# A change to a kernel

A Trainium2 kernel in raw Bass. Each change is traced through the code before it is run; then its result is given, and at the end why.

## The inputs

From the reference program:

~~~python
D_MODEL = 1024
BATCH = 1
SEQ = 256
DEPTH = 2
CHUNK = 64
MIX_WIDTH = D_MODEL
N_MIXERS = 4
GROUP_WIDTH = MIX_WIDTH // N_MIXERS
POOL_WINDOWS = (2, 4, 8, 16)
POOL_GROUP = GROUP_WIDTH // len(POOL_WINDOWS)
SGU_HEADS = 4
SGU_BLOCK = 128
SGU_HEAD_DIM = GROUP_WIDTH // SGU_HEADS
LRU_BLOCKS = 4
LRU_BLOCK_DIM = GROUP_WIDTH // LRU_BLOCKS
CONV_WIDTH = 4
LRU_C = 8.0
HGRN_HEADS = 4
HGRN_HEAD_DIM = GROUP_WIDTH // HGRN_HEADS
N_IN_SLICES = 9
IN_WIDTH = N_IN_SLICES * GROUP_WIDTH
D_FF = 7 * D_MODEL // 2
N_EXPERTS = 8
TOP_K = 2
N_DENSE = (DEPTH + 1) // 2
N_MOE = DEPTH // 2
EPS = 1e-6
MIN_FORGET = 1e-30
kernel_name = 'hybrid_stream_block'
~~~

The reference program's inputs, by name, type and shape:

~~~text
x: float32 [1, 256, 1024]
c: float32 [1, 1024]
w_mod: float32 [2, 1024, 6144]
b_mod: float32 [2, 6144]
norm_mix: float32 [2, 1024]
norm_ffn: float32 [2, 1024]
norm_final: float32 [1024]
w_in: float32 [2, 1024, 2304]
w_out: float32 [2, 1024, 1024]
pool_w: float32 [2, 4, 64, 64]
pool_scale: float32 [2, 256]
pool_out_norm: float32 [2, 256]
sgu_ws: float32 [2, 4, 128, 128]
sgu_b: float32 [2, 4, 128]
sgu_out_norm: float32 [2, 256]
conv_w: float32 [2, 4, 256]
conv_b: float32 [2, 256]
lru_wa: float32 [2, 4, 64, 64]
lru_ba: float32 [2, 256]
lru_wx: float32 [2, 4, 64, 64]
lru_bx: float32 [2, 256]
lru_lambda: float32 [2, 256]
lru_out_norm: float32 [2, 256]
hgrn_gamma: float32 [2, 256]
hgrn_out_norm: float32 [2, 256]
ffn_w1: float32 [1, 1024, 3584]
ffn_w3: float32 [1, 1024, 3584]
ffn_w2: float32 [1, 3584, 1024]
router_w: float32 [1, 1024, 8]
router_b: float32 [1, 8]
moe_w1: float32 [1, 8, 1024, 3584]
moe_w3: float32 [1, 8, 1024, 3584]
moe_w2: float32 [1, 8, 3584, 1024]
~~~

## The kernel

This version passes the check below. Parts that the changes do not touch are left out, as marked.

~~~python
from contextlib import ExitStack
import concourse.bass as bass
from concourse import mybir
P = 128
D = 1024
KB = D // P
T = 256
TT = T // P
DEPTH = 2
G = 256
CB = G // P
HD = 64
# ... lines 13 to 16 left out
DFF = 7 * D // 2
W = 512
NJ = DFF // W
# ... lines 20 to 24 left out
C = 16
# ... lines 26 to 30 left out
RING = 6
# ... lines 32 to 48 left out
COLS = {n: i * G for i, n in enumerate(("pa", "pu", "pv", "px", "pg", "dq", "dfz", "di", "dg"))}
GROUPS = ("dfz", "di", "dq", "px", "pg", "pv", "pa", "pu", "dg")
# ... lines 51 to 58 left out
HIGHS = 3
assert UNITS % HIGHS == 0
QUARTERS = [u for j in range(NJ + 1) for u in
            ([(w, j, 2 * i + hb) for i in range(2) for w in ("w1", "w3") for hb in range(2)] if j < NJ else [])
            + ([("w2", j - 1, hb) for hb in range(HB)] if j else [])]
QUARTER = {u: m for m, u in enumerate(QUARTERS)}
PAIR = 2
# ... lines 66 to 71 left out
MOE_ORDER = []
# ... lines 73 to 83 left out
        self.sem, self.names = sem, names
        self.count = 0
        self.index = {n: i + 1 for i, n in enumerate(names)}
    def at(self, name, rep=0):
        return rep * len(self.names) + self.index[name]
# ... lines 89 to 99 left out
STEPS = {
# ... lines 101 to 135 left out
    "mix_t":
        ("dfz ws di dq kt px u0 u1 u2 u3 pg pv sc0 wa wx gram pa sc1 ssc aband pu apool ssa dg z o ssb ssd "
# ... lines 138 to 145 left out
        ("s").split(),
    "res_v":
        ("r0 r1 r2 r3 r4 r5 r6 r7").split(),
    "ffn_v":
# ... lines 150 to 155 stand in the diff
        ("h0 h1 a0 a1 a2 a3 a4 a5 a6").split(),
    "ffn_h":
        ("q").split(),
    "ffn_l":
        ("q").split(),
    "ffn_u":
# ... lines 162 to 236 left out
def hybrid_stream_block(nc, a, out):
    ctx = ExitStack()
    with ctx:
        def sb(name, shape, dt=F32):
            return ctx.enter_context(nc.sbuf_tensor(name, shape, dt))
        def sem(name):
            return ctx.enter_context(nc.semaphore(name))
        shared = ExitStack()
        ring = shared.enter_context(nc.sbuf_tensor("ring", [P, RING, KB * W], F32))
        shared.close()
        ring_low = sb("ring_low", [P, RING, KB * W], F32R)
        x = sb("x", [P, TT, D])
        shared = ExitStack()
        h_high = shared.enter_context(nc.sbuf_tensor("h_high", [P, KB, T], F32R))
# ... lines 251 to 257 left out
        ident, ones, head_ones, triu, lower, before, iota_f = (consts[:, i, :] for i in range(7))
# ... lines 259 to 276 left out
        low = ExitStack()
        shared = ExitStack()
        h_low = shared.enter_context(nc.sbuf_tensor("h_low", [P, KB, T], F32R))
        shared.enter_context(nc.sbuf_tensor("mod_acc_place", [P, 2, D], F32R))
        tmp_r = shared.enter_context(nc.sbuf_tensor("tmp_r", [P, 14, G * CB], F32R))
        at_high = shared.enter_context(nc.sbuf_tensor("at_high", [P, 2, W], F32R))
        shared.close()
        h_t = low.enter_context(nc.sbuf_tensor("h_t", [P, KB, T], F32))
        mod_acc = low.enter_context(nc.sbuf_tensor("mod_acc", [P, 2, D], F32))
# ... lines 286 to 291 stand in the diff
        blocks = low.enter_context(nc.sbuf_tensor("blocks", [P, 3, CB, P], F32))
        ws_t = low.enter_context(nc.sbuf_tensor("ws_t", [P, NH, P], F32))
        x_pad = low.enter_context(nc.sbuf_tensor("x_pad", [P, CB, CONV - 1 + T], F32))
        s_full = v_wide[:, :, :].rearrange("p t (h n) -> p t h n", h=NH)
        prow = tmp[0:NROWS, 0, 0:DEPTH * P].rearrange("p (l n) -> p l n", l=DEPTH)
        mod_row = tmp[0:1, 4:8, :]
        low.close()
        moe_mem = ExitStack()
        def mb(name, shape, dt=F32):
            return moe_mem.enter_context(nc.sbuf_tensor(name, shape, dt))
# ... lines 302 to 323 left out
        index = mb("index", [P, 2, 2, PAIR, 2 * PAIR], I32)
# ... lines 325 to 330 left out
        bank = [ctx.enter_context(nc.psum_tensor(f"bank{i}", [P, W], F32)) for i in range(8)]
        landed = [sem(f"landed_{i}") for i in range(RING)]
# ... lines 333 to 355 left out
        def steps(name):
            return Steps(sem(name), STEPS[name])
        pre_v, pre_a, pre_t = steps("pre_v"), steps("pre_a"), steps("pre_t")
        first_v, mod_v, mod_t, mod_e = steps("first_v"), steps("mod_v"), steps("mod_t"), steps("mod_e")
        first_t, first_a = steps("first_t"), steps("first_a")
        gate_t, gate_v = steps("gate_t"), steps("gate_v")
        norm_v, norm_a, norm_t = steps("norm_v"), steps("norm_a"), steps("norm_t")
        mix_v, mix_a, mix_t = steps("mix_v"), steps("mix_a"), steps("mix_t")
        tri_d, tri_e, tri_q = steps("tri_d"), steps("tri_e"), steps("tri_q")
        chain_v = steps("chain_v")
# ... lines 366 to 371 stand in the diff
        disp_v, choice_v = steps("disp_v"), steps("choice_v")
        split_a, split_v = steps("split_a"), steps("split_v")
        fill_b = steps("fill_b")
        again_v = steps("again_v")
        slot_v, slot_a, gather_t = steps("slot_v"), steps("slot_a"), steps("gather_t")
        moe_v, moe_a, moe_t = steps("moe_v"), steps("moe_a"), steps("moe_t")
        spread_t, spread_a = steps("spread_t"), steps("spread_a")
        index_t, index_v, row_v, pick_v = steps("index_t"), steps("index_v"), steps("row_v"), steps("pick_v")
        comb_v, comb_a, comb_t = steps("comb_v"), steps("comb_a"), steps("comb_t")
        fill_v, fill_a, sum_v = steps("fill_v"), steps("fill_a"), steps("sum_v")
        end_v, end_a, half_t = steps("end_v"), steps("end_a"), steps("half_t")
        last_v, last_a, last_t = steps("last_v"), steps("last_a"), steps("last_t")
        def done(eng, ins, s, name, rep=0):
            s.said(name)
            eng.wait_ge(s.sem, s.at(name, rep))
        def mark(ins, s, name):
            s.said(name)
# ... lines 389 to 403 left out
        def mod_summed(l, n, half=1):
# ... lines 405 to 432 left out
        for kind, j in FFN_ORDER:
# ... lines 434 to 440 left out
        NPRE = len(chunks)
        number = {key: n for n, (key, _, _) in enumerate(chunks)}
# ... lines 443 to 449 left out
        def arrived(eng, key):
            n = number[key]
            eng.wait_ge(landed[n % RING], 16 * (n // RING + 1))
        def moe_slot(u, i):
            return slot(NPRE + u * NCH + i)
        def moe_low(u, i):
            return ring_low[:, (NPRE + u * NCH + i) % RING, :]
        def moe_arrived(eng, q, g, u, i):
            n = NPRE + u * NCH + i
            turns = PAIR * NCH // RING
            eng.wait_ge(landed[n % RING], ((n // RING + 1) + turns * (q * (NE // PAIR) + g)) * 16)
        def unit_at(r, m):
# ... lines 462 to 467 stand in the diff
            kind, j, hb = u
            place = tensor[:, number[("ffn", kind, j)] % RING, :]
            if kind == "w2":
                return place.rearrange("p (o b n) -> p o b n", o=1, n=D)[:, :, hb, :]
            return place.rearrange("p (k n) -> p k n", n=W)[:, :, hb * P:(hb + 1) * P]
        def quarter_high(m):
            t = tmp_r[:, 6 + 2 * (m % HIGHS):8 + 2 * (m % HIGHS), :].rearrange("p a n -> p (a n)")
            if QUARTERS[m][0] == "w2":
                return t.rearrange("p (o n) -> p o n", o=1)
            return t.rearrange("p (k n) -> p k n", n=P)
        def gated_high(j):
            return tmp_r[:, 12:14, :] if j % 2 else at_high[:, :, :]
# ... lines 480 to 495 left out
        def _(eng):
            for n, (key, src, _) in enumerate(chunks):
# ... lines 498 to 506 left out
                if key == ("mod", 0, "sc1", 1):
                    eng.dma_start(dst[:, 0:KB // 2, :], src[:, 0:KB // 2, :]).then_inc(s_early, 16)
                    eng.dma_start(dst[:, KB // 2:, :], src[:, KB // 2:, :]).then_inc(landed[n % RING], 16)
                elif key == ("win", 0, WIN_ORDER[0]):
                    eng.dma_start(dst[:, :, 0:G], src[:, :, 0:G]).then_inc(s_dfz, 16)
                    eng.dma_start(dst[:, :, G:], src[:, :, G:]).then_inc(landed[n % RING], 16)
                else:
                    eng.dma_start(dst, src).then_inc(landed[n % RING], 16)
            most_tokens = []
            def load_pass(q):
                for c in range(NE * NCH):
# ... lines 518 to 527 left out
                    kind, j, half = MOE_ORDER[i]
                    we = a[f"moe_{kind}"][0, e]
                    place = slot(NPRE + c)
# ... lines 531 to 538 left out
                    eng.dma_start(dst, src).then_inc(landed[(NPRE + c) % RING], 16)
# ... lines 540 to 558 left out
        def _(eng):
# ... lines 560 to 656 left out
            eng.wait_ge(norm_t.sem, norm_t.at("t3", 3))
            for tt in range(TT):
                eng.wait_ge(split_a.sem, split_a.at(f"x{tt}"))
                done(eng, eng.tensor_tensor(xn_low[:, tt, :], xn[:, tt, :], xn_high[:, tt, :].bitcast(F32),
                                            ALU.subtract).then_inc(split_v.sem, 1), split_v, f"x{tt}")
# ... lines 662 to 703 left out
        def _(eng):
            mm = nc.tensor.matmul
            def row_sum_columns(l, part):
# ... lines 707 to 717 left out
                mark(ins.then_inc(mod_t.sem, 1), mod_t, "sum")
# ... lines 719 to 725 left out
            def first_sum(n, half):
# ... lines 727 to 729 left out
                mark(ins.then_inc(first_t.sem, 1), first_t, f"r{half}")
            def first_turn(n, half):
# ... lines 732 to 736 left out
                if half:
                    mark(ins.then_inc(mod_t.sem, 1), mod_t, "sum")
# ... lines 739 to 741 left out
            def row_sum_wide(l, which, b):
# ... lines 743 to 747 left out
                mark(ins.then_inc(gate_t.sem, 1), gate_t, "sum")
            def turn_xn(q):
                for tt in range(TT):
                    eng.wait_ge(norm_v.sem, norm_v.at(f"xn{tt}", q))
                    for b in range(4):
# ... lines 753 to 755 left out
                        if tt == TT - 1:
                            mark(ins.then_inc(norm_t.sem, 1), norm_t, f"t{b}")
# ... lines 758 to 760 left out
            def mixers(l):
                free = {"px": (mix_a, "sig"), "pg": (mix_v, "v"), "pv": (mix_a, "q"), "pa": (mix_a, "xp"),
                        "pu": (mix_a, "gate_c"), "dg": (mix_a, "gv1")}
                def project(name, halves=(0, 1), between=None):
                    b = bank[GROUPS.index(name) % 3]
                    c, off = COLS[name] // W, COLS[name] % W
                    if name == "dfz" and l == 0:
                        eng.wait_ge(s_dfz, 16)
                    elif halves[0] == 0:
                        arrived(eng, ("win", l, c))
                        if name in free:
                            s, reader = free[name]
                            eng.wait_ge(s.sem, s.at(reader, l))
                    w = wide(("win", l, c))
                    for i in halves:
                        for k in range(KB):
                            if name == "dfz" and i == 0:
                                h_made(2 * l, k)
                            if name in ("di", "pv", "pa"):
                                ins = mm(b[:, i * G:(i + 1) * G], h_t[:, k, i * P:(i + 1) * P], w[:, k, off:off + G],
                                         start=k == 0, stop=k == KB - 1)
                            else:
                                ins = mm(b[:, i * T:(i + 1) * T], w[:, k, off + i * P:off + (i + 1) * P], h_t[:, k, :],
                                         start=k == 0, stop=k == KB - 1)
                            if i == 1 and k == KB - 1:
# ... lines 786 to 791 stand in the diff
                    mark(ins.then_inc(mix_t.sem, 1), mix_t, name)
                project("dfz")
                eng.wait_ge(s_ws, 32 * (l + 1))
# ... lines 795 to 802 stand in the diff
                        ins = nc.tensor.transpose(bank[4][:, tt * G + i * P:tt * G + (i + 1) * P],
                                                  tmp[:, 4, i * T + tt * P:i * T + (tt + 1) * P], ident)
                mark(ins.then_inc(mix_t.sem, 1), mix_t, "kt")
                project("px")
                def chunk_updates(n):
# ... lines 808 to 810 left out
                    for q in range(2):
                        h = 2 * i + q
                        for rows in range(2):
                            r = slice(rows * HD, (rows + 1) * HD)
# ... lines 815 to 818 left out
                    mark(ins.then_inc(mix_t.sem, 1), mix_t, f"u{n}")
# ... lines 820 to 826 left out
                def leaf_scores(i):
                    def between(n):
# ... lines 829 to 837 left out
                        if n == 2 * S - 1:
                            mark(ins.then_inc(mix_t.sem, 1), mix_t, f"sc{i}")
# ... lines 840 to 844 left out
                for k, name in ((1, "wa"), (2, "wx")):
# ... lines 846 to 848 left out
                    mark(ins.then_inc(mix_t.sem, 1), mix_t, name)
# ... lines 850 to 856 left out
                mark(ins.then_inc(mix_t.sem, 1), mix_t, "gram")
# ... lines 858 to 876 left out
                mark(ins.then_inc(mix_t.sem, 1), mix_t, "aband")
# ... lines 878 to 883 left out
                mark(ins.then_inc(mix_t.sem, 1), mix_t, "apool")
# ... lines 885 to 918 left out
                mark(ins.then_inc(mix_t.sem, 1), mix_t, "z")
                mark(from_states(1).then_inc(mix_t.sem, 1), mix_t, "o")
# ... lines 921 to 924 left out
                for n, (name, g) in enumerate((("yc1", 2), ("ya1", 0), ("yb1", 1), ("yd1", 3))):
                    if n == 1:
# ... lines 927 to 931 left out
                        mark(mm(bank[7][:, :], head_ones, tmp[:, 2, :], start=True, stop=True).then_inc(mix_t.sem, 1),
# ... lines 933 to 941 left out
                    for tt in range(TT):
                        for half in range(2):
# ... lines 944 to 947 left out
                            if n == 3:
                                mark(ins.then_inc(mix_t.sem, 1), mix_t, f"wout{2 * tt + half}")
# ... lines 950 to 952 left out
            def down(m, j, hb, tt, half, last):
                w_h, w_l = quarter_high(m), quarter(ring_low, QUARTERS[m])
# ... lines 955 to 960 left out
            def ffn():
                for m, (kind, j, hb) in enumerate(QUARTERS):
# ... lines 963 to 965 left out
                    w_h, w_l = quarter_high(m), quarter(ring_low, QUARTERS[m])
# ... lines 967 to 983 left out
                    else:
# ... lines 985 to 993 left out
                        for tt in range(TT):
                            for half in range(2):
                                n = 2 * tt + half
                                if last:
                                    ins = down(m - 1, j, hb - 1, tt, half, False)
                                    if n == 3:
                                        mark(ins.then_inc(ffn_u.sem, 1), ffn_u, "q")
# ... lines 1001 to 1064 left out
            def one_expert(q, g, u):
# ... lines 1066 to 1071 left out
                def up(J, name, first, middle=None):
# ... lines 1073 to 1075 left out
                    for half in range(n_j):
# ... lines 1077 to 1081 left out
                        w_l = moe_low(u, i).rearrange("p (k n) -> p k n", n=cols)
                        for part in range(2):
                            m = 2 * i + part
                            w_h = w_high[:, m % HIGHS, :].rearrange("p (k n) -> p k n", n=cols)
# ... lines 1086 to 1101 left out
                def down(j):
                    i = MOE_ORDER.index(("w2", j, 0))
                    eng.wait_ge(moe_v.sem, moe_v.at(f"al{j}", r))
                    w_l = moe_low(u, i).rearrange("p (b n) -> p b n", n=D)
                    for part in range(2):
                        m = 2 * i + part
                        w_h = w_high[:, m % HIGHS, :].rearrange("p (b n) -> p b n", n=D)
# ... lines 1109 to 1118 left out
                def last_down(j):
                    i = MOE_ORDER.index(("w2", j, 0))
                    eng.wait_ge(moe_v.sem, moe_v.at(f"al{j}", r))
                    w_l = moe_low(u, i).rearrange("p (b n) -> p b n", n=D)
                    for half in range(2):
                        c = slice(half * W, (half + 1) * W)
                        for part in range(2):
                            m = 2 * i + part
                            w_h = w_high[:, m % HIGHS, :].rearrange("p (b n) -> p b n", n=D)
# ... lines 1128 to 1251 left out
            mark(ins.then_inc(pre_t.sem, 1), pre_t, "rows")
# ... lines 1253 to 1286 left out
        def _(eng):
# ... lines 1288 to 1352 left out
            def norm_x(q):
                for tt in range(TT):
                    eng.wait_ge(norm_a.sem, norm_a.at(f"rt{tt}", q))
                    done(eng, nc.vector.reciprocal(norm_s[:, 2, tt:tt + 1], norm_s[:, 1, tt:tt + 1]).then_inc(norm_v.sem, 1),
                         norm_v, f"rc{tt}", q)
                    done(eng, ts_(xn[:, tt, :], x[:, tt, :], norm_s[:, 2, tt:tt + 1], None, ALU.mult).then_inc(norm_v.sem, 1),
                         norm_v, f"xn{tt}", q)
            def norm_h(q):
                for b in (1, 3):
                    eng.wait_ge(norm_t.sem, norm_t.at(f"t{b}", q))
                    for i in range(2):
                        k = 2 * b + i
                        done(eng, ts_(h_t[:, k, :], bank[4 + b][:, i * T:(i + 1) * T],
                                      mod_col[:, 2 * q + 1, k:k + 1], mod_col[:, 2 * q, k:k + 1], ALU.mult, ALU.add).then_inc(norm_v.sem, 1),
# ... lines 1367 to 1378 left out
            def mixers(l):
# ... lines 1380 to 1411 left out
                v(tt_(t(2), t(1), t(2), ALU.subtract).then_inc(mix_v.sem, 1), "bk")
                b16, bk16 = by(1, C), by(2, C)
                v(tt_(by(4, C), b16[:, :, C - 1:C].to_broadcast([P, CB * NC, C]), bk16,
                      ALU.subtract).then_inc(mix_v.sem, 1), "kd")
                middle = b16[:, :, S - 1:S].to_broadcast([P, CB * NC, S])
                eng.wait_ge(s_pad, 2 * (l + 1))
                v(tt_(by(13, C)[:, :, 0:S], middle, bk16[:, :, 0:S], ALU.subtract).then_inc(mix_v.sem, 1), "ok")
                v(tt_(by(11, C)[:, :, S:C], b16[:, :, S:C], middle, ALU.subtract).then_inc(mix_v.sem, 1), "oq")
# ... lines 1420 to 1428 left out
                eng.wait_ge(mix_t.sem, mix_t.at("di", l))
# ... lines 1430 to 1433 left out
                for r in range(S):
                    done(eng, tt_(tri[:, r, :, 0:r + 1], b8[:, :, r:r + 1].to_broadcast([P, NS, r + 1]),
                                  bk8[:, :, 0:r + 1], ALU.subtract).then_inc(tri_d.sem, 1), tri_d, "d", l * S + r)
# ... lines 1437 to 1443 left out
                    done(eng, tt_(tri[:, r, :, 0:r + 1], tri[:, r, :, 0:r + 1],
                                  q8[:, :, r:r + 1].to_broadcast([P, NS, r + 1]), ALU.mult).then_inc(tri_q.sem, 1),
                         tri_q, "q", l * S + r)
                v(tt_(by(11, C)[:, :, S:C], by(11, C)[:, :, S:C], by(0, C)[:, :, S:C], ALU.mult).then_inc(mix_v.sem, 1),
# ... lines 1448 to 1453 stand in the diff
                    v(ts_(t(7)[:, c], x_pad[:, i, 0:T], par("conv_w", l, i), par("conv_b", l, i), ALU.mult, ALU.add).then_inc(mix_v.sem, 1),
                      f"cv{i}0")
                    for k in range(1, CONV):
                        v(stt(out=t(7)[:, c], in0=x_pad[:, i, k:k + T], scalar=par("conv_w", l, k * CB + i),
# ... lines 1458 to 1476 left out
                v(ts_(small[:, 1, 0:2], small[:, 0, 0:2], -1.0 / G, None, ALU.mult).then_inc(mix_v.sem, 1), "mu")
# ... lines 1478 to 1546 left out
            def mod_step(l, n, step):
                half, first = step // (KB // 2), step % (KB // 2) * 2
                if step == 0:
                    if l == 0:
                        eng.wait_ge(mod_t.sem, mod_t.at("sum", n - 2))
                    elif n >= 2:
                        eng.wait_ge(mod_t.sem, mod_t.at("sum", 4 + n - 2))
                    else:
                        eng.wait_ge(gate_t.sem, gate_t.at("sum", n))
                key = ("mod", l, MOD_PARTS[n], half)
                if first == 0:
                    arrived(eng, key)
                dst = mod_acc[:, n % 2, half * W:(half + 1) * W]
                for k in range(first, first + 2):
                    if k == 0:
                        ins = ts_(dst, wide(key)[:, 0, :], c_act[:, 0:1], None, ALU.mult)
                    else:
                        ins = stt(out=dst, in0=wide(key)[:, k, :], scalar=c_act[:, k:k + 1], in1=dst,
                                  op0=ALU.mult, op1=ALU.add)
                    done(eng, ins.then_inc(mod_v.sem, 1), mod_v, f"c{half}k{k}", len(MOD_PARTS) * l + n - 2)
            def quarter_rest(m):
# ... lines 1568 to 1573 stand in the diff
                    eng.wait_ge(part_a.sem, part_a.at(f"h{half}"))
                    done(eng, tt_(h_low[:, k, :], h_t[:, k, :], h_high[:, k, :].bitcast(F32), ALU.subtract).then_inc(part_v.sem, 1),
                         part_v, f"h{half}")
# ... lines 1577 to 1582 stand in the diff
                        eng.wait_ge(ffn_a.sem, ffn_a.at(f"s{i}", jj))
                        eng.wait_ge(ffn_u.sem, ffn_u.at("q", m - 2))
                        if jj >= 2:
                            eng.wait_ge(ffn_u.sem, ffn_u.at("q", QUARTER["w2", jj - 2, 3]))
                        done(eng, tt_(tmp[:, 2 + 2 * (jj % 2) + i, :], tmp[:, i, :], bank[2 + i][:, :], ALU.mult).then_inc(ffn_v.sem, 1),
# ... lines 1588 to 1595 stand in the diff
                        at_low(j - 1)
                    if (kind, j, hb) == ("w2", NJ - 2, 2):
                        at_low(j + 1)
            def at_low(j):
                eng.wait_ge(part_a.sem, part_a.at(f"a{j}"))
                a0 = 2 + 2 * (j % 2)
                done(eng, tt_(tmp_r[:, a0:a0 + 2, :], tmp[:, a0:a0 + 2, :], gated_high(j).bitcast(F32),
                              ALU.subtract).then_inc(part_v.sem, 1), part_v, f"a{j}")
            def token_weights():
# ... lines 1605 to 1610 left out
                done_(nc.vector.reciprocal(r, r).then_inc(route_v.sem, 1), "w1")
                done_(tt_(er, er, r, ALU.mult).then_inc(route_v.sem, 1), "w2")
# ... lines 1613 to 1628 left out
            def routing():
# ... lines 1630 to 1653 left out
                done_(tt_(d, m2, m1, ALU.subtract).then_inc(route_v.sem, 1), "diff")
# ... lines 1655 to 1663 left out
            def fill_low(part, rep, u):
                halves = ((0, 0, 2), (2, 2, 2)) if (u, part) == (0, 0) else ((part, 4 * part, 4),)
                for name, k, n in halves:
                    eng.wait_ge(fill_a.sem, fill_a.at(f"h{u}{name}", rep))
                    done(eng, tt_(x_low[:, u, k:k + n, :], x_slots[:, k:k + n, u, :], x_high[:, u, k:k + n, :].bitcast(F32),
                                  ALU.subtract).then_inc(fill_v.sem, 1), fill_v, f"l{u}{name}", rep)
# ... lines 1670 to 1688 left out
            def low(r, u, m):
                c = slice(m % 2 * (KB * W // 2), (m % 2 + 1) * (KB * W // 2))
                eng.wait_ge(high_made, unit_at(r, m))
                tt_(moe_low(u, m // 2)[:, c], moe_slot(u, m // 2)[:, c], w_high[:, m % HIGHS, :].bitcast(F32),
                    ALU.subtract).then_inc(low_made, 1)
# ... lines 1694 to 1701 left out
            def indices(g):
# ... lines 1703 to 1706 left out
                done(eng, nc.vector.tensor_copy(index[:, g % 2, 1, :, :], sums).then_inc(index_v.sem, 1), index_v, "t", g)
                done(eng, nc.vector.tensor_copy(index[:, g % 2, 0, :, :], index_f[:, :, :]).then_inc(index_v.sem, 1), index_v, "i", g)
# ... lines 1709 to 1714 left out
            def y_rest(half, rep):
                c = slice(half * W, (half + 1) * W)
                eng.wait_ge(comb_a.sem, comb_a.at(f"yh{half}", rep))
                done(eng, tt_(y_low[:, c], act_m[:, half, :], y_high[:, c].bitcast(F32),
                              ALU.subtract).then_inc(comb_v.sem, 1), comb_v, f"yl{half}", rep)
# ... lines 1720 to 1725 left out
            def two_experts(q, g):
                for u in range(PAIR):
# ... lines 1728 to 1739 left out
                    def act_lows(j):
                        eng.wait_ge(moe_a.sem, moe_a.at(f"ah{j}", r))
                        done(eng, tt_(act_low[:, j % 2, :], bank[6 + j % 2][:, :], act_high[:, j % 2, :].bitcast(F32),
                                      ALU.subtract).then_inc(moe_v.sem, 1), moe_v, f"al{j}", r)
# ... lines 1744 to 1798 left out
            def experts(q):
                if q:
                    eng.wait_ge(s_again, 16)
                    done(eng, tt_(xn_low[:, :, :], xn[:, :, :], xn_high[:, :, :].bitcast(F32),
                                  ALU.subtract).then_inc(again_v.sem, 1), again_v, "x")
# ... lines 1804 to 1835 left out
                done(eng, tt_(y_low[:, W:D], act_m[:, 0, :], y_high[:, W:D].bitcast(F32),
                              ALU.subtract).then_inc(last_v.sem, 1), last_v, "yl0", q)
# ... lines 1838 to 1887 left out
            pv(tt_(small[:, 4, 0:CB], g0, small[:, 3, 0:CB], ALU.subtract).then_inc(pre_v.sem, 1), "gd0")
            pv(tt_(small[:, 4, CB:2 * CB], g1, small[:, 3, 0:CB], ALU.subtract).then_inc(pre_v.sem, 1), "gd1")
# ... lines 1890 to 1896 left out
            pv(tt_(floor_col[:, 0, 0, :], e0, e0, ALU.subtract).then_inc(pre_v.sem, 1), "lb0")
            pv(tt_(floor_col[:, 1, 0, :], e1, e0, ALU.subtract).then_inc(pre_v.sem, 1), "lb1")
# ... lines 1899 to 1903 left out
            pv(tt_(sm(2), sm(2), sm(7), ALU.subtract).then_inc(pre_v.sem, 1), "ls")
            pv(ts_(lru_k[:, :, 0, :], sm(2), LRU_C, None, ALU.mult).then_inc(pre_v.sem, 1), "lk0")
            pv(ts_(lru_k[:, :, 1, :], sm(2), -LRU_C, None, ALU.mult).then_inc(pre_v.sem, 1), "lk1")
            eng.wait_ge(s_const, MIX_CONSTS)
            for l in range(DEPTH):
# ... lines 1909 to 1914 stand in the diff
                        quarter_rest(m)
                    else:
                        low(0, 0, m)
                gate(l, 0, (bank[4], bank[5]))
# ... lines 1919 to 1921 left out
                if l == 0:
                    ffn()
                    residual(1, [bank[4 + n][:, :] for n in range(4)],
                             [[(out_t, f"o{n}", 0)] for n in range(3)] + [[(ffn_u, "q", len(QUARTERS) - 1)]])
# ... lines 1926 to 1935 left out
        def _(eng):
# ... lines 1937 to 1952 left out
            def norm(q):
# ... lines 1954 to 1958 left out
                for b in (0, 2):
                    eng.wait_ge(norm_t.sem, norm_t.at(f"t{b}", q))
# ... lines 1961 to 1967 left out
            def token_high(tt):
                eng.wait_ge(norm_v.sem, norm_v.at(f"xn{tt}", 3))
                done(eng, act(xn_high[:, tt, :], xn[:, tt, :], ACT.Copy).then_inc(split_a.sem, 1), split_a, f"x{tt}")
            def mixers(l):
# ... lines 1972 to 1990 left out
                for name, i, c in (("ek", 13, slice(0, S)), ("eq", 11, slice(S, C))):
                    off = t(i).rearrange("p (n s) -> p n s", s=C)[:, :, c]
                    s(act(off, off, ACT.Exp).then_inc(mix_a.sem, 1), name)
# ... lines 1994 to 1997 left out
                eng.wait_ge(mix_t.sem, mix_t.at("dq", l))
                s(act(t(0), bank[2][:, :], ACT.Silu).then_inc(mix_a.sem, 1), "q")
                eng.wait_ge(mix_t.sem, mix_t.at("kt", l))
                s(act(t(5), bank[4][:, :], ACT.Copy).then_inc(mix_a.sem, 1), "kt")
# ... lines 2002 to 2004 left out
                s(act(x_pad[:, :, CONV - 1:], rows2(bank[0][:, :]), ACT.Copy).then_inc(mix_a.sem, 1), "xp")
# ... lines 2006 to 2031 left out
                s(act(small[:, 3, 0:2], small[:, 2, 0:2], ACT.Sqrt, bias=eps_col[:, 0:1], scale=1.0 / G).then_inc(mix_a.sem, 1),
# ... lines 2033 to 2036 left out
                s(act(t(5), bank[0][:, :], ACT.Copy).then_inc(mix_a.sem, 1), "pa")
# ... lines 2038 to 2040 left out
                s(act(t(9)[:, 0:T], bank[3][:, 0:T], ACT.Sqrt, bias=eps_col[:, 0:1], scale=1.0 / G).then_inc(mix_a.sem, 1),
                  "rtc")
                eng.wait_ge(mix_t.sem, mix_t.at("aband", l))
                s(act(t(0), bank[4][:, :], ACT.Copy).then_inc(mix_a.sem, 1), "pd")
                eng.wait_ge(mix_t.sem, mix_t.at("apool", l))
                for i in range(CB):
                    c = slice(i * T, (i + 1) * T)
                    s(act(t(8)[:, c], bank[5][:, c], ACT.Copy, scale=par("pool_scale", l, i)).then_inc(mix_a.sem, 1),
# ... lines 2049 to 2051 left out
                s(act(t(10)[:, T:2 * T], bank[7][:, 0:T], ACT.Sqrt, bias=eps_col[:, 0:1], scale=1.0 / G).then_inc(mix_a.sem, 1),
# ... lines 2053 to 2062 left out
                s(act(t(10)[:, 0:T], bank[5][:, 0:T], ACT.Sqrt, bias=eps_col[:, 0:1], scale=1.0 / G).then_inc(mix_a.sem, 1),
                  "rtb")
                eng.wait_ge(mix_t.sem, mix_t.at("ssd", l))
                s(act(t(5), bank[7][:, :], ACT.Sqrt, bias=eps_col[:, 0:1], scale=1.0 / HD).then_inc(mix_a.sem, 1),
                  "rtd")
            def quarter_first(m):
                kind, j, hb = QUARTERS[m]
# ... lines 2070 to 2075 stand in the diff
                    k = slice(half * KB // 2, (half + 1) * KB // 2)
                    done(eng, act(h_high[:, k, :], h_t[:, k, :], ACT.Copy).then_inc(part_a.sem, 1),
                         part_a, f"h{half}")
                for m, (kind, j, hb) in enumerate(QUARTERS):
# ... lines 2080 to 2085 stand in the diff
                        if jj:
                            eng.wait_ge(ffn_v.sem, ffn_v.at(f"a{i}", jj - 1))
                        done(eng, act(tmp[:, i, :], bank[i][:, :], ACT.Silu).then_inc(ffn_a.sem, 1),
                             ffn_a, f"s{i}", jj)
                        if (jj, i) == (NJ - 1, 1):
                            done(eng, act(norm_s[:, 1, 0:1], eps_col[:, 0:1], ACT.Sqrt).then_inc(table_a.sem, 1),
                                 table_a, "sqrt")
                    if (kind, hb) == ("w1", 3) and j:
                        at_highs(j - 1)
                    if (kind, j, hb) == ("w2", NJ - 2, 2):
                        at_highs(j + 1)
            def at_highs(j):
                eng.wait_ge(ffn_v.sem, ffn_v.at("a1", j))
                if j >= 2:
                    eng.wait_ge(ffn_u.sem, ffn_u.at("q", QUARTER["w2", j - 2, 3]))
                a0 = 2 + 2 * (j % 2)
                done(eng, act(gated_high(j), tmp[:, a0:a0 + 2, :], ACT.Copy).then_inc(part_a.sem, 1),
# ... lines 2103 to 2112 left out
            def fill_high(part, rep, u, between=None):
                halves = ((0, 0, 2), (2, 2, 2)) if (u, part) == (0, 0) else ((part, 4 * part, 4),)
                for name, first, n in halves:
# ... lines 2116 to 2118 left out
                    done(eng, act(x_high[:, u, k, :], x_slots[:, k, u, :], ACT.Copy).then_inc(fill_a.sem, 1),
                         fill_a, f"h{u}{name}", rep)
            def high(q, g, u, m):
# ... lines 2122 to 2127 left out
                act(w_high[:, m % HIGHS, :], moe_slot(u, m // 2)[:, c], ACT.Copy).then_inc(high_made, 1)
            def y_first(half, rep):
                eng.wait_ge(comb_v.sem, comb_v.at(f"yg{half}", rep))
                done(eng, act(y_high[:, half * W:(half + 1) * W], act_m[:, half, :], ACT.Copy).then_inc(comb_a.sem, 1),
                     comb_a, f"yh{half}", rep)
            def two_experts(q, g):
                for u in range(PAIR):
# ... lines 2135 to 2139 left out
                    def act_highs(j):
                        eng.wait_ge(moe_t.sem, moe_t.at(f"t{j}", r))
                        done(eng, act(act_high[:, j % 2, :], bank[6 + j % 2][:, :], ACT.Copy).then_inc(moe_a.sem, 1),
                             moe_a, f"ah{j}", r)
                    def gated(j):
                        eng.wait_ge(unit_used, used_at(r, last_unit("w1", j // 2)))
# ... lines 2146 to 2149 left out
                    for m in range(UNITS):
# ... lines 2151 to 2156 left out
                        if m == 13 and (q or last):
                            at = spread_rep(q, g, u)
                            eng.wait_ge(spread_t.sem, spread_t.at("s", at))
                            done(eng, act(spread[:, :], bank[7][:, 0:T], ACT.Copy).then_inc(spread_a.sem, 1),
# ... lines 2161 to 2188 left out
            def experts(q):
                if q:
                    eng.wait_ge(disp_v.sem, disp_v.at("d11", pair(q, 0)))
                    done(eng, act(spread[:, :].rearrange("p (t n) -> p t n", t=TT), dispatch[:, :, 0, :].bitcast(F32),
                                  ACT.Copy).then_inc(slot_a.sem, 1), slot_a, "spread")
# ... lines 2194 to 2209 left out
                done(eng, act(y_high[:, W:D], act_m[:, 0, :], ACT.Copy).then_inc(last_a.sem, 1), last_a, "yh0", q)
            def final(rep):
# ... lines 2212 to 2225 left out
                for half in range(2):
                    eng.wait_ge(end_v.sem, end_v.at("f1" if half else "rc1", rep))
                    o = out_place(1)[:, half * W:(half + 1) * W]
                    done(eng, act(o, o, ACT.Copy, scale=norm_s[:, 2, 1:2]).then_inc(end_a.sem, 1), end_a, f"o1{half}", rep)
# ... lines 2230 to 2268 left out
            for n in range(2):
                for half in range(2):
                    eng.wait_ge(first_t.sem, first_t.at(f"r{half}", n))
                    done(eng, act(mod_row[:, 2 * n + half, :], bank[half][0:1, :], ACT.Copy).then_inc(first_a.sem, 1),
                         first_a, f"r{half}", n)
            eng.wait_ge(s_const, MIX_CONSTS)
            for l in range(DEPTH):
# ... lines 2276 to 2281 stand in the diff
                eng.wait_ge(mix_v.sem, mix_v.at("yd1", l))
                for m in range(HIGHS):
                    if l == 0:
                        quarter_first(m)
# ... lines 2286 to 2319 left out
~~~

## The check

Each version is built for the chip and then run in the instruction-level simulator with its race detector on. The run must end, and the outputs must be finite and agree with the reference within bounds. A version can fail by a data race, a semaphore race, a deadlock, NaN or inf, wrong values, a read of memory that it has not written, or a refusal by the build. The simulator fills memory that was never written with NaN and refuses most reads of bytes that still belong to an earlier tile. The race detector takes semaphore waits and drains, with what follows from them, as order. Queue order serves between TensorE's matmuls and transposes, except in the row-tile case below; on another engine it does not order a compute instruction's write after an earlier compute instruction's read, whatever the distance. It also counts as data races, when nothing orders them, two engines on one PSUM bank and 32-partition quadrant, reads included; two matmuls from different row tiles of one tiling mode into one bank and quadrant; and two Pool instructions in which different Q7 cores both read or both write the same 16 partitions, the cores being counted from each operand's start partition. A wait on an engine's compute instruction covers its earlier compute instructions. Most reads of SBUF or PSUM bytes last written under another tensor's name are refused, padding included.

## Change 1, to the kernel above

~~~diff
--- before.py
+++ after.py
@@ -150,6 +150,8 @@
         ("a0 a1").split(),
     "ffn_a":
         ("s0 s1").split(),
+    "proj_a": [f"{n}{half}" for n in ("di", "h", "dq") for half in range(2)],
+    "proj_v": [f"{n}{half}" for n in ("di", "h", "dq") for half in range(2)] + ["zero"],
     "part_a":
         ("h0 h1 a0 a1 a2 a3 a4 a5 a6").split(),
     "part_v":
@@ -286,6 +288,9 @@
         tmp = low.enter_context(nc.sbuf_tensor("tmp", [P, 14, G * CB], F32))
         v_wide = low.enter_context(nc.sbuf_tensor("v_wide", [P, 2, W], F32))
         tri = low.enter_context(nc.sbuf_tensor("tri", [P, S, NS, S], F32))
+        shared = ExitStack()
+        proj_low = shared.enter_context(nc.sbuf_tensor("proj_low", [P, KB, T], F32R))
+        shared.close()
         state = low.enter_context(nc.sbuf_tensor("state", [P, CB, NC, HD], F32))
         band_a = low.enter_context(nc.sbuf_tensor("band_a", [P, NH, EDGE], F32))
         band_b = low.enter_context(nc.sbuf_tensor("band_b", [P, NH, P], F32))
@@ -366,6 +371,7 @@
         res_v = steps("res_v")
         ffn_v, ffn_a = steps("ffn_v"), steps("ffn_a")
         part_a, part_v = steps("part_a"), steps("part_v")
+        proj_a, proj_v = steps("proj_a"), steps("proj_v")
         ffn_h, ffn_l, ffn_u = steps("ffn_h"), steps("ffn_l"), steps("ffn_u")
         out_t, table_a, table_s = steps("out_t"), steps("table_a"), steps("table_s")
         route_v, route_a, route_t = steps("route_v"), steps("route_a"), steps("route_t")
@@ -462,6 +468,16 @@
             return r * UNITS + m + 1
         def used_at(r, m):
             return r * UNITS + m + 1
+        def proj_w(tensor, name):
+            c, off = COLS[name] // W, COLS[name] % W
+            place = tensor[:, number["win", 1, c] % RING, :]
+            return place.rearrange("p (k n) -> p k n", n=W)[:, :, off:off + G]
+        def proj_w_high(name):
+            if name == "di":
+                place = ring_low[:, number["win", 1, 4] % RING, KB * G:]
+            else:
+                place = tmp_r[:, 7:11, :].rearrange("p a n -> p (a n)")
+            return place.rearrange("p (k n) -> p k n", n=G)
         def s_off(tt):
             return tmp[:, 2 if tt == 0 else 13, :]
         def quarter(tensor, u):
@@ -786,6 +802,23 @@
                                 mark(ins.then_inc(mix_t.sem, 1), mix_t, name)
                             if between:
                                 between(i * KB + k)
+                def project_three(name):
+                    b = bank[GROUPS.index(name) % 3]
+                    eng.wait_ge(proj_v.sem, proj_v.at("h1" if name == "di" else "dq1"))
+                    w_h, w_l = proj_w_high(name), proj_w(ring_low, name)
+                    for i in range(2):
+                        for k in range(KB):
+                            c = slice(i * P, (i + 1) * P)
+                            o = b[:, i * T:(i + 1) * T]
+                            if name == "di":
+                                terms = [(h_high[:, k, c], w_h[:, k, :]), (h_high[:, k, c], w_l[:, k, :]),
+                                         (proj_low[:, k, c], w_h[:, k, :])]
+                            else:
+                                terms = [(w_h[:, k, c], h_high[:, k, :]), (w_h[:, k, c], proj_low[:, k, :]),
+                                         (w_l[:, k, c], h_high[:, k, :])]
+                            for n, (still, moving) in enumerate(terms):
+                                ins = mm(o, still, moving, start=k == 0 and n == 0, stop=k == KB - 1 and n == 2)
+                    mark(ins.then_inc(mix_t.sem, 1), mix_t, name)
                 def channel_sum(b, src, name):
                     for i in range(CB):
                         ins = mm(b[:, 0:T], ones, src[:, i * T:(i + 1) * T], start=i == 0, stop=i == CB - 1)
@@ -795,8 +828,12 @@
                 for h in range(NH):
                     ins = nc.tensor.transpose(bank[3][:, h * P:(h + 1) * P], ws_t[:, h, :], ident)
                 mark(ins.then_inc(mix_t.sem, 1), mix_t, "ws")
-                project("di")
-                project("dq")
+                if l:
+                    project_three("di")
+                    project_three("dq")
+                else:
+                    project("di")
+                    project("dq")
                 eng.wait_ge(mix_a.sem, mix_a.at("kh", l))
                 for tt in range(TT):
                     for i in range(CB):
@@ -1448,6 +1485,9 @@
                   "om")
                 values_by_chunk(2)
                 values_by_chunk(3)
+                if l:
+                    eng.wait_ge(mix_t.sem, mix_t.at("dq", l))
+                    done(eng, nc.vector.memset(state[:, :, 0, :], 0.0).then_inc(proj_v.sem, 1), proj_v, "zero")
                 eng.wait_ge(mix_a.sem, mix_a.at("xp", l))
                 for i in range(CB):
                     c = slice(i * T, (i + 1) * T)
@@ -1568,6 +1608,15 @@
                 eng.wait_ge(ffn_h.sem, ffn_h.at("q", m))
                 mark(tt_(quarter(ring_low, QUARTERS[m]), quarter(ring, QUARTERS[m]),
                          quarter_high(m).bitcast(F32), ALU.subtract).then_inc(ffn_l.sem, 1), ffn_l, "q")
+            def proj_rest(name, half):
+                k = slice(half * KB // 2, (half + 1) * KB // 2)
+                eng.wait_ge(proj_a.sem, proj_a.at(f"{name}{half}"))
+                if name == "h":
+                    ins = tt_(proj_low[:, k, :], h_t[:, k, :], h_high[:, k, :].bitcast(F32), ALU.subtract)
+                else:
+                    ins = tt_(proj_w(ring_low, name)[:, k, :], proj_w(ring, name)[:, k, :],
+                              proj_w_high(name)[:, k, :].bitcast(F32), ALU.subtract)
+                mark(ins.then_inc(proj_v.sem, 1), proj_v, f"{name}{half}")
             def ffn():
                 for half in range(2):
                     k = slice(half * KB // 2, (half + 1) * KB // 2)
@@ -1577,6 +1626,8 @@
                 for m, (kind, j, hb) in enumerate(QUARTERS):
                     if m >= HIGHS - 1:
                         quarter_rest(m)
+                    if m >= len(QUARTERS) - 2:
+                        proj_rest("di", m - len(QUARTERS) + 2)
                     if m >= 2 and QUARTERS[m - 2][0] == "w3" and QUARTERS[m - 2][2] % 2 == 1:
                         _, jj, hh = QUARTERS[m - 2]
                         i = hh // 2
@@ -1588,8 +1639,12 @@
                              ffn_v, f"a{i}", jj)
                     if m == 12:
                         gate(0, 1, (bank[6], bank[7]))
-                    if kind != "w2":
-                        mod_step(*((1, j - 1) if j else (0, 5)), m - QUARTER["w1", j, 0])
+                    if m < QUARTER["w1", 1, 0]:
+                        mod_step(0, 5, m)
+                    elif QUARTER["w1", 1, 0] + 4 <= m < QUARTER["w2", NJ - 1, 0]:
+                        at = m - QUARTER["w1", 1, 0]
+                        if at % 12 >= 4:
+                            mod_step(1, at // 12, at % 12 - 4)
                     if kind == "w2" and hb == 1 and 1 <= j < 5:
                         mod_columns(1, MOD_PARTS[j - 1])
                     if (kind, hb) == ("w1", 3) and j:
@@ -1909,6 +1964,9 @@
                 if l:
                     norm_x(2 * l)
                     norm_h(2 * l)
+                    for name in ("h", "dq"):
+                        for half in range(2):
+                            proj_rest(name, half)
                 mixers(l)
                 for m in range(HIGHS - 1):
                     if l == 0:
@@ -2070,6 +2128,13 @@
                 if hb == 0 or kind != "w2" and hb == 2:
                     arrived(eng, ("ffn", kind, j))
                 mark(act(quarter_high(m), quarter(ring, QUARTERS[m]), ACT.Copy).then_inc(ffn_h.sem, 1), ffn_h, "q")
+            def proj_first(name, half):
+                k = slice(half * KB // 2, (half + 1) * KB // 2)
+                if name == "h":
+                    ins = act(h_high[:, k, :], h_t[:, k, :], ACT.Copy)
+                else:
+                    ins = act(proj_w_high(name)[:, k, :], proj_w(ring, name)[:, k, :], ACT.Copy)
+                mark(ins.then_inc(proj_a.sem, 1), proj_a, f"{name}{half}")
             def ffn():
                 eng.wait_ge(norm_v.sem, norm_v.at("h7", 1))
                 for half in range(2):
@@ -2080,6 +2145,11 @@
                     if m >= HIGHS:
                         eng.wait_ge(ffn_u.sem, ffn_u.at("q", m - HIGHS))
                         quarter_first(m)
+                    if m == len(QUARTERS) - 2:
+                        arrived(eng, ("win", 1, 3))
+                        eng.wait_ge(ffn_u.sem, ffn_u.at("q", QUARTER["w2", NJ - 2, 3]))
+                        for half in range(2):
+                            proj_first("di", half)
                     if m >= HIGHS and QUARTERS[m - HIGHS][0] == "w1" and QUARTERS[m - HIGHS][2] % 2 == 1:
                         _, jj, hh = QUARTERS[m - HIGHS]
                         i = hh // 2
@@ -2276,6 +2346,14 @@
                 norm(2 * l)
                 if l == 0:
                     layer_constants()
+                else:
+                    eng.wait_ge(norm_t.sem, norm_t.at("t3", 2))
+                    eng.wait_ge(norm_v.sem, norm_v.at("h7", 2))
+                    for half in range(2):
+                        proj_first("h", half)
+                    arrived(eng, ("win", 1, 2))
+                    for half in range(2):
+                        proj_first("dq", half)
                 done(eng, act(small[:, 15, 0:1], eps_col[:, 0:1], ACT.Sigmoid).then_inc(table_s.sem, 1),
                      table_s, "sigmoid", l)
                 mixers(l)
~~~

### Trace

1. The diff, hunk by hunk.
   - STEPS gains `proj_a` (di0 di1 h0 h1 dq0 dq1) and `proj_v` (the same plus zero).
   - `proj_low`, [P, 8, 256] F32R, is placed after `tri` and closed, so `state` and what follows start at the same address.
   - Two semaphores are added.
   - Helpers `proj_w` and `proj_w_high` are added. The latter gives the upper half of the ring slot of win(1,4) for di, and `tmp_r[:, 7:11]` for dq.
   - TensorE gains `project_three`, used in layer 1 for di (bank 1) and dq (bank 2).
   - VectorE gains a memset of `state[:, :, 0, :]`, `proj_rest`, two di calls in the last trips of `ffn`, a new `mod_step` schedule, and four calls before `mixers(1)`.
   - ScalarE gains `proj_first`, di calls at m = 82, and h and dq calls after `norm(2)`.

2. Counts and shapes. NJ = 7, so QUARTERS holds 8 + 6·12 + 4 = 84 units; w2,6,0 is 80 and w2,5,3 is 79. `proj_w_high("dq")` has 4·512 = 2048 elements = 8·256. The di place is 4096 − 2048 = 2048 elements. Columns: dfz 1536 and di 1792 lie in chunk 3, dq 1280 in chunk 2 at offset 256, dg 2048 in chunk 4 at offset 0. Both `proj_w` views are [P, 8, 256]. All shapes agree.

3. Semaphore order. ScalarE issues di0 di1 at m = 82, then h0 h1, then dq0 dq1. VectorE issues di0 at m = 82, di1 at m = 83, then h0 h1 dq0 dq1, then zero inside `mixers(1)`. Both match STEPS, and each semaphore has one incrementing engine.

4. Can `proj_low` damage `state`? `proj_low` takes 8·256·4 = 8192 bytes. With T/C = 16 chunks, `state` takes 2·16·64·4 = 8192, so the overlay stays within `state`. The old contents were last needed by layer 0's "o" matmuls, which precede the layer 0 output that VectorE has waited for. Chunk 0's zeros are lost, and the memset restores them under the name `state`. It waits `mix_t.at("dq", l)`, which follows all reads of `proj_low` in `project_three`. It is issued with `done`, before the `xp` wait. The lines of the state chain are left out; it needs the u updates, which TensorE issues after px, and nothing printed puts it before the memset.

5. Does h_high have a safe writer in layer 1? ScalarE waits `norm_t.at("t3", 2)` and `norm_v.at("h7", 2)`. The first ends the transposes of xn, the second ends VectorE's h_t writes; ScalarE's own h_t writes come in `norm`. VectorE then waits `proj_a` h before reading h_high and h_t. TensorE waits `proj_v` h1, issued after VectorE's waits on `proj_a`, so h_high is covered too. What lies under h_high is left out; layer 0 already fills it at the same point.

6. dq high in tmp_r 7..10. Earlier readers are the FFN matmuls through quarter 83. Layer 0's residual waits `ffn_u` 83, and norm_x(2) and h7 follow it, so ScalarE's wait on h7 covers them. Next, does the mixer write tmp 7..10 before dq ends? The printed early steps use t(1), t(2), by(4), by(13), by(11). t(7) is written after `xp`, which follows px and so dq; t(8), t(9), t(10) appear still later. Some early lines are left out. No printed line conflicts.

7. The di weights. `arrived(eng, ("win", 1, 3))` at m = 82 gates ScalarE's read of the ring. With win(1,3) numbered N, win 2, 1, 0, 4 are N+1 to N+4 in order of use, so slot (N+4)%6 was last used by chunk N−2. ScalarE waits for `ffn_u` 79, the last use of w2,5, which fits N−2 if w2,6 is N−1. The chunk table is left out. Is the upper half untouched by the load of win(1,4)? It is if that 256-column chunk is packed by 256; a stride of 512 would have its rows k = 4..7 land there. The layout lines are left out, so this stays the main open risk; the helper's `KB * G:` fits only a packed chunk.

8. Deadlock at m = 82? ScalarE has passed `ffn_u` 79. Win(1,3) needs the slot of N−6, a chunk of the group 68..79 or earlier, whose consumers need no trip past 79. VectorE's last mod step is m = 79, before its wait at 82 on `proj_a`. TensorE for 80 and 81 needs ScalarE and VectorE quarters already issued. No cycle.

9. The mod schedule. m = 0..7 gives (0,5). For m = 12..19, at = 4..11 gives (1,0) steps 0..7; m = 36..43 gives (1,2); m = 72..79 gives (1,5). Every step runs once, in order. `mod_columns(1, MOD_PARTS[0])` runs at w2,1,1 = m 29, after 19; the fourth runs at m = 65, after (1,3) ends at 55. TensorE's row-sum places are left out. If one sat at a group's ninth quarter it would wait for a step behind its own quarter. The columns one group later suggest the sum sits after the group, where the steps are done. Slot pressure: about five chunks a group against six slots, and the second half is used by the group's last quarter, before the next group's chunk must replace it.

10. TensorE operands. All three terms are F32R on both sides. Per half, start occurs once at k = 0, n = 0. The Trainium skill's PSUM page says a starting matmul clears the bank's written bits, not its data. Half 0 is complete when half 1 starts, so nothing is lost. Terms are high·high, high·low and low·high in both orientations; di puts tokens on output partitions, dq puts channels there, as `project` does. The dropped `arrived` for dq is replaced through ScalarE's `arrived(eng, ("win", 1, 2))`, then `proj_a`, then `proj_v` dq1.

11. In-place low parts. VectorE writes ring_low over the same ring bytes of di; dfz reads columns 0..255 of each row and di 256..511, so names do not mix. For dq, pg reads columns 0..255 of chunk 2. ScalarE's reads of ring are ended by `proj_a` before the overwrite.

12. Weighing. No printed line shows a certain fault. The riskiest new access is ScalarE's write of di high into the spare half of the win(1,4) slot. It is closed for the old tenant by the wait on `ffn_u` at w2,5,3, and depends on packed placement for the new one. Second comes the shifted mod schedule against unseen TensorE waits. The `state` overlay is closed by the zero memset. The forecast is a pass.

Verdict before the run: it passes the check (chance of passing: 75 in 100).

### Result

The version passed the check. It also gave the right result on a Trainium2 chip.

## Why change 1 passed

A near version read memory that it had not written, or went out of bounds:

~~~text
RuntimeError: Attempt to read data for sbuf tensor state (id: 43) accessed memory that's potentially conflicting with
  - proj_low (line 292, 
~~~

From that version to this one:

~~~diff
--- before.py
+++ after.py
@@ -152,5 +152,5 @@
         ("s0 s1").split(),
     "proj_a": [f"{n}{half}" for n in ("di", "h", "dq") for half in range(2)],
-    "proj_v": [f"{n}{half}" for n in ("di", "h", "dq") for half in range(2)],
+    "proj_v": [f"{n}{half}" for n in ("di", "h", "dq") for half in range(2)] + ["zero"],
     "part_a":
         ("h0 h1 a0 a1 a2 a3 a4 a5 a6").split(),
@@ -1486,4 +1486,7 @@
                 values_by_chunk(2)
                 values_by_chunk(3)
+                if l:
+                    eng.wait_ge(mix_t.sem, mix_t.at("dq", l))
+                    done(eng, nc.vector.memset(state[:, :, 0, :], 0.0).then_inc(proj_v.sem, 1), proj_v, "zero")
                 eng.wait_ge(mix_a.sem, mix_a.at("xp", l))
                 for i in range(CB):
~~~

The riskiest point is the overlay of `proj_low` on the bytes of `state`. The allocation closes `shared` before `state`, so both start at one address. In layer 1, `proj_rest("h", ...)` writes these bytes as `proj_low`, and `project_three` reads them.

The line that keeps it right is `nc.vector.memset(state[:, :, 0, :], 0.0)`, after `mix_t.at("dq", l)`. `mix_t` "dq" is incremented by the last matmul of `project_three("dq")`, so every `proj_low` read is over. The memset then makes chunk 0 belong to `state` again and sets it to zero.

The near version lacks only this wait, the memset and the step name "zero". Its message names a read of `state` over bytes of `proj_low`. The deciding rule is the check's: most reads of bytes last written under another tensor's name are refused. The part read is likely chunk 0, the one that this memset covers; the lines that fill and read the other chunks are left out. Without the memset chunk 0 would hold low parts of h in place of the starting zeros, so the chip would likely compute wrong states too (not run).

The trace in hindsight. The forecast was right. Step 4 decided it: it named the lost zeros of chunk 0, the memset and the wait on "dq", and the near version's message confirms that danger. One clause of step 5 does not hold: layer 0 fills `h_high` in `ffn`, after its mixers and after `norm_v` "h7" of norm 1, while this change fills it before `mixers(1)`. Layer 0 is therefore no precedent for what the mixers may keep under `h_high`. The other steps stand.

Recounted: 84 quarters, w2,5,3 at 79, `mod_step` (1,0) at 12..19 and (1,5) at 72..79, and 8192 bytes for `proj_low`.

Step 4 lacked the place of the state chain, which is left out. Its NC = 16 follows from the printed shape `[P, CB * NC, C]` over the 512 columns of a `tmp` row. Step 7 guessed the packed placement of win(1,4), step 8 the slot order, and step 9 the places of the row sums; step 6 lacked some early mixer lines. The pass settles these doubts for the checker, and the right result on the chip agrees.

To carry over. When a temporary is laid over a buffer whose first part is expected to keep zeros from earlier, check that this part is written again under its own name, after a wait that covers the last read of the temporary.
